# A change to a kernel

A Trainium2 kernel in raw Bass. Each change is traced through the code before it is run; then its result is given, and at the end why.

## The inputs

From the reference program:

~~~python
D_MODEL = 2048
BATCH = 1
SEQ = 256
DEPTH = 2
N_MIXERS = 4
N_REPEAT = max(DEPTH // N_MIXERS, 1)
BLK = 128
NEG = -1e30
EPS = 1e-6
F32 = jnp.float32
REL_BUCKETS = 32
REL_MAX_DIST = 2048
REL_HEADS = 32
MLA_HEADS = 16
MLA_Q_RANK = 512
MLA_KV_RANK = 512
MLA_NOPE = 128
MLA_ROPE = 64
MLA_V = 128
ROPE_THETA = 10000.0
SWA_Q_HEADS = 32
SWA_KV_HEADS = 4
SWA_HEAD_DIM = 64
SWA_WINDOW = 128
DIL_HEADS = 32
DIL_HEAD_DIM = 64
DIL_PAIRS = ((128, 1), (512, 4), (2048, 16))
FOX_HEADS = 16
FOX_HEAD_DIM = 128
D_FF = 5632
CONV_WIDTH = 3
kernel_name = 'hybrid_interleaved_mla_swa_dilated_fox'
_drawn_inputs = setup_inputs
def setup_inputs(seed: int = 0) -> dict:
    key = jax.random.key(seed)
    ks = iter(jax.random.split(key, 32))
    R, D = N_REPEAT, D_MODEL
    def w(shape, fan_in):
        return jax.random.normal(next(ks), shape, F32) * fan_in ** -0.5
    def gain(shape):
        return 1.0 + 0.02 * jax.random.normal(next(ks), shape, F32)
    def small(shape, scale):
        return scale * jax.random.normal(next(ks), shape, F32)
    x = jax.random.normal(next(ks), (BATCH, SEQ, D), F32)
    offset = jax.random.randint(next(ks), (BATCH, 1), 0, 1024, dtype=jnp.int32)
    positions = offset + jnp.arange(SEQ, dtype=jnp.int32)[None, :]
    swa_qkv = (SWA_Q_HEADS + 2 * SWA_KV_HEADS) * SWA_HEAD_DIM
    return {
        'x': x,
        'positions': positions,
        'rel_bias': small((REL_BUCKETS, REL_HEADS), 0.3),
        'norm_mix': gain((DEPTH, D)),
        'norm_ffn': gain((DEPTH, D)),
        'mla_w_in': w((R, D, MLA_Q_RANK + MLA_KV_RANK + MLA_ROPE), D),
        'mla_g_q': gain((R, MLA_Q_RANK)),
        'mla_g_kv': gain((R, MLA_KV_RANK)),
        'mla_w_qb': w((R, MLA_Q_RANK, MLA_HEADS * (MLA_NOPE + MLA_ROPE)), MLA_Q_RANK),
        'mla_w_kvb': w((R, MLA_KV_RANK, MLA_HEADS * (MLA_NOPE + MLA_V)), MLA_KV_RANK),
        'mla_w_o': w((R, MLA_HEADS * MLA_V, D), MLA_HEADS * MLA_V),
        'swa_w_qkv': w((R, D, swa_qkv), D),
        'swa_b_qkv': small((R, swa_qkv), 0.02),
        'swa_sinks': small((R, SWA_Q_HEADS), 0.5),
        'swa_w_o': w((R, SWA_Q_HEADS * SWA_HEAD_DIM, D), SWA_Q_HEADS * SWA_HEAD_DIM),
        'swa_b_o': small((R, D), 0.02),
        'dil_w_qkv': w((R, D, 3 * DIL_HEADS * DIL_HEAD_DIM), D),
        'dil_w_o': w((R, DIL_HEADS * DIL_HEAD_DIM, D), DIL_HEADS * DIL_HEAD_DIM),
        'fox_w_in': w((R, D, 3 * FOX_HEADS * FOX_HEAD_DIM + FOX_HEADS), D),
        'fox_b_f': 2.0 + small((R, FOX_HEADS), 0.5),
        'fox_w_o': w((R, FOX_HEADS * FOX_HEAD_DIM, D), FOX_HEADS * FOX_HEAD_DIM),
        'ffn_w_in': w((DEPTH, D, 2 * D_FF), D),
        'ffn_conv_w': w((DEPTH, CONV_WIDTH, 2 * D_FF), CONV_WIDTH),
        'ffn_conv_b': small((DEPTH, 2 * D_FF), 0.01),
        'ffn_w_out': w((DEPTH, D_FF, D), D_FF),
        'final_norm': gain((D,)),
    }
def setup_inputs(seed=0):
    import zlib
    import numpy as np
    out = dict(_drawn_inputs(seed))
    spreads = {}
    factors = {'norm_mix': 5.507,
     'norm_ffn': 2.704,
     'mla_g_q': 8.0,
     'mla_g_kv': 8.0,
     'swa_b_qkv': 3.205,
     'swa_sinks': 31.234,
     'swa_b_o': 24.264,
     'ffn_conv_b': 5.372,
     'final_norm': 7.424}
    for name, (base, spread) in spreads.items():
        noise = np.random.default_rng([zlib.crc32(name.encode()), seed]).standard_normal(out[name].shape)
        drawn = base * np.exp(spread * noise) if base else spread * noise
        out[name] = __import__('jax').numpy.asarray(drawn.astype(out[name].dtype))
    for name, factor in factors.items():
        out[name] = (out[name] * factor).astype(out[name].dtype)
    return out
~~~

## The kernel

This version passes the check below. Parts that the changes do not touch are left out, as marked.

~~~python
import math
from contextlib import ExitStack
import numpy as np
import concourse.bass as bass
from concourse import mybir
F32 = mybir.dt.float32
F32R = mybir.dt.float32r
I32 = mybir.dt.int32
ALU = mybir.AluOpType
ACT = mybir.ActivationFunctionType
P = 128
T = 256
D = 2048
KT = D // P
FF = 5632
FT = FF // P
RANK = 512
HEADS_A, NOPE, ROPE, VDIM = 16, 128, 64, 128
HEADS_B, KV_B, DH = 32, 4, 64
QKV_B = (HEADS_B + 2 * KV_B) * DH
EPS = 1e-6
NEG = -1e30
THETA = 10000.0
BUCKETS, MAX_DIST, WINDOW = 32, 2048, 128
SLOTS = 4
CH = 1024
EARLY = 3
AHEAD = 8
# ... lines 29 to 34 stand in the diff
CT = 2 * FT
FFN_TURNS = FT // 4
PC_CONVB = PC_CONVW + 2 * 3 * CT
PC_END = PC_CONVB + 2 * CT
class Phase:
    def __init__(self, chunk0, chunks, group0, groups):
        self.c0, self.n, self.g0, self.ng = chunk0, chunks, group0, groups
        self.c1, self.g1 = chunk0 + chunks, group0 + groups
def phases():
    out, c, g = {}, 0, 0
    for name, n, m in (("a_in", 18, 3), ("a_q", 16, 8), ("a_kv", 16, 8), ("a_out", 32, 4),
                       ("f0_in", 176, 22), ("f0_out", 88, 4), ("b_in", 40, 5), ("b_out", 32, 4),
                       ("f1_in", 176, 22), ("f1_out", 88, 4)):
        out[name] = Phase(c, n, g, m)
        c, g = c + n, g + m
    return out, c
PH, CHUNKS = phases()
XP = 8
OP0 = {"x": 0, "lat": 8, "a_out": 10, "f0_in": 14, "f0_out": 25, "b_out": 29, "f1_in": 33}
SQ0 = {"lat": 0, "a_out": 2, "f0_out": 6, "b_out": 10}
NORM_SQ = [None, 1, 2, 6, 10, 14]
UNITS_A, UNITS_B = HEADS_A // 2, HEADS_B // 2
Q_AHEAD = [2 * QCOLS if 2 * k + AHEAD_2 + 1 < 2 * UNITS_A else CH for k in range(UNITS_A)]
def b_count(g):
    first = g.c if g.i is None else g.c + g.k
    n = g + 1 - sum(PH[p].ng for p in ("a_q", "a_out", "f0_out", "b_out") if first > PH[p].g0)
    return n - (PH["b_in"].ng - 1) if first > PH["b_in"].g0 else n
OUT_EARLY = [(0, c) for c in range(6)] + [(1, c) for c in range(6)] + [(0, 6), (0, 7), (1, 6), (1, 7)]
Q0 = PH["b_in"].c0 + 16
def b_banks(g):
    return {PH["b_in"].g0 + 1: 0, PH["b_in"].g0 + 2: 4, PH["b_in"].g0 + 3: 6, PH["b_in"].g0 + 4: 4,
            PH["b_out"].g0: 6, PH["b_out"].g0 + 1: 4}[g]
def attention_banks(ph_out):
    scores = 4 * (ph_out.g0 % 2)
    return scores, 4 - scores, 6 - scores
class Lin:
    def __init__(self, c, k=0, i=None):
        self.c, self.k, self.i = c, k, i
    def __add__(self, d):
        return Lin(self.c + d, self.k, self.i)
    def __sub__(self, d):
        return self + (-d)
    def times(self, m):
        return Lin(self.c * m, self.k * m, self.i)
    def over(self, d):
        assert self.i is None or self.k % d == 0
        return Lin(self.c // d, self.k // d, self.i)
    def mod(self, d):
        assert self.i is None or self.k % d == 0
        return self.c % d
    @property
    def v(self):
        return self.c if self.i is None else self.i * self.k + self.c
def sl(n, size):
    return slice(n.v, n.v + size) if n.i is None else bass.ds(n.v, size)
def repeat(eng, start, end, body):
    if end > start:
        with eng.Fori(start, end) as i:
            body(i)
class Steps:
    def __init__(self, eng, sem):
        self.eng, self.sem, self.n, self.at = eng, sem, 0, None
    def __call__(self, ins):
        ins.then_inc(self.sem, 1)
        self.n += 1
        return ins
    def sync(self):
        self.eng.wait_ge(self.sem, Lin(self.n, *(self.at or ())).v)
    def loop(self, start, end, per, body):
        n0 = self.n
        def inner(i):
            self.n, self.at = n0 - start * per, (per, i)
            body(i)
            assert self.n == n0 - start * per + per, f"steps in the loop: {self.n - n0 + start * per}"
        if end > start:
            repeat(self.eng, start, end, inner)
        self.n, self.at = n0 + (end - start) * per, None
def build(nc, xt, x_rows, final_gain, positions, rel_bias, params, weights, swa_b_v, swa_sinks, c_ident, c_rot, c_invf, c_mask,
          c_onehot, out):
    bias_dram = nc.dram_tensor("bias_rows", [HEADS_B, P, 384], F32, kind="Internal").ap()
    h_dram = nc.dram_tensor("h_rows", [KT, T, P], F32, kind="Internal").ap()
    top = [(nc.sbuf_base + 63) // 64 * 64]
    def region(nbytes):
        at = top[0]
        top[0] += (nbytes + 31) // 32 * 32
        assert top[0] <= nc.sbuf_usable_end, (top[0], nc.sbuf_usable_end)
        return at
    def place(name, shape, dt, at):
        return nc.alloc_sbuf_tensor_at(name, shape, dt, offset=at)
# ... lines 124 to 138 stand in the diff
    rs_col = new("rs_col", [P, 8])
    sqa = new("sqa", [P, T])
    eps = new("eps", [P, 1])
    neg_max = new("neg_max", [P, 2, 4])
    exp_sums = new("exp_sums", [P, 2, 4])
    ri = new("ri", [P, 2, 4])
    sinkc = new("sinkc", [P, HEADS_B])
    nsink = new("nsink", [P, HEADS_B])
    fence = new("fence", [P, 12])
    probs = [place("probs0", [P, 2, 384], F32, r_cg), place("probs1", [P, 2, 384], F32, r_half_b)]
    top[0] = (top[0] + 127) // 128 * 128 + 32
    ra = region(KT * 2 * T * 4)
    op_in = place("op_in", [P, KT, 2, T], F32R, ra)
    yt = place("yt", [P, 2, D], F32, ra)
    gain_row = place("gain_row", [P, D], F32, ra + 2 * D * 4)
    h_blocks = [place(f"h_blocks{b}", [P, 4 * T], F32, ra + 3 * D * 4 + 4 * T * 4 * b) for b in range(2)]
    probs_t = [place("probs_t0", [P, 2, 384], F32, ra), place("probs_t1", [P, 2, 384], F32, ra + 29312)]
    scores_sb = place("scores_sb", [P, 2, 2, 384], F32, ra + 3072)
    st_q = place("st_q", [P, 2, 2, T], F32, ra + 9216)
    st_r = place("st_r", [P, 2, T], F32, ra + 13312)
    st_v = place("st_v", [P, 2, 2, T], F32, ra + 15360)
    mask = place("mask", [P, 384], F32, ra + 19456)
    k_rope = place("k_rope", [P, T], F32, ra + 20992)
    xr = place("xr", [P, 2, T], F32, ra + 22016)
# ... lines 163 to 171 stand in the diff
    op_att = place("op_att", [P, KT, 2, T], F32R, r_o)
    op_lat = place("op_lat", [P, 8, 2, T], F32R, r_o)
    onehot = place("onehot", [BUCKETS + 1, 384], F32, rg + 20480)
    relb = place("relb", [BUCKETS + 1, HEADS_B], F32, rg + 22016)
    q_nope = place("q_nope", [P, HEADS_A, T], F32, rg)
    q_rope = place("q_rope", [P, UNITS_A, T], F32, rg + 16384)
    k_nope = place("k_nope", [P, HEADS_A, T], F32, rg + 24576)
    v_mla = place("v_mla", [P, 2, HEADS_A * VDIM], F32, rg + 40960)
    k_pad = place("k_pad", [P, 2, T], F32, r_o + 25600)
    x_tok = place("x_tok", [P, 2, D], F32, rg)
    diag = place("diag", [P, T], F32, r_o + 25600)
    diag_eps = place("diag_eps", [P, T], F32, r_o + 26624)
    cos = place("cos", [P, T], F32, r_o + 16384)
    sin = place("sin", [P, T], F32, r_o + 17408)
    rot = place("rot", [P, P], F32, r_o + 18432)
    rsq = place("rsq", [P, T], F32, r_o + 18944)
    rsk = place("rsk", [P, T], F32, r_o + 19968)
    sqb = place("sqb", [P, T], F32, r_o + 20992)
    ang = place("ang", [P, T], F32, r_o + 22016)
    turn = place("turn", [P, T], F32, r_o + 23040)
    posi = place("posi", [P, T], I32, r_o + 24064)
    invf = place("invf", [P, 1], F32, r_o + 25088)
    q_win = place("q_win", [P, 2, 4, T], F32, rg)
    k_both = place("k_both", [P, KV_B, T], F32, rg + 8192)
    probs_b = [place(f"probs_b{p}", [P, 2, 384], F32, rg + 12288 + 3072 * p) for p in range(2)]
    probs_tb = [place(f"probs_tb{p}", [P, 2, 384], F32, rg + 18432 + 3072 * p) for p in range(2)]
    scores_b = place("scores_b", [P, 2, 2, 386], F32, r_half_b)
    win_bias = place("win_bias", [P, HEADS_B, T], F32, rg + 24576)
    v_win = cv[:, 2:4, :]
    bvrow = up[:, 0, 2:T + 2]
    ctx = ExitStack()
    with ctx:
        ps = ctx.enter_context(nc.psum_tensor("ps", [P, 8, 512], F32))
        def sem(name):
            return ctx.enter_context(nc.semaphore(name))
        x_in = [sem(f"x_in{q}") for q in range(XP)]
        x_rows_in = [sem(f"x_rows_in{half}") for half in range(2)]
        x_rms = sem("x_rms")
        first_raw = [sem(f"first_raw{q}") for q in range(SLOTS)]
        first_x_hi = sem("first_x_hi")
        first_x_lo = sem("first_x_lo")
        first_hi = sem("first_hi")
        first_lo = sem("first_lo")
        x_diag = sem("x_diag")
        c_in = sem("c_in")
        par_in = sem("par_in")
        conv_in = sem("conv_in")
        rope_in = sem("rope_in")
        mask_in = sem("mask_in")
        bias_out = sem("bias_out")
        win_bias_in = [sem(f"win_bias_in{k}") for k in range(4)]
        sinks_in = sem("sinks_in")
        stored = sem("stored")
        ones_set = sem("ones_set")
        const_set = sem("const_set")
        bias_row_product = sem("bias_row_product")
        brow_ready = sem("brow_ready")
        raw_full = [sem(f"raw_full{s}") for s in range(SLOTS)]
        hi_ready = sem("hi_ready")
        lo_ready = sem("lo_ready")
        chunk_used = sem("chunk_used")
        b_copied = sem("b_copied")
        banks_free = sem("banks_free")
        operand_in_cv = sem("operand_in_cv")
        operand_hi = sem("operand_hi")
        operand_lo = sem("operand_lo")
        squares_added = sem("squares_added")
        norm_sum = sem("norm_sum")
        norm_root_taken = sem("norm_root_taken")
        dve_done = sem("dve_done")
        pool_done = sem("pool_done")
        angle_ready = sem("angle_ready")
        trig_ready = sem("trig_ready")
        k_rope_ready = sem("k_rope_ready")
        k_pad_ready = sem("k_pad_ready")
        rope_rotated = sem("rope_rotated")
        rope_read = sem("rope_read")
        q_ready = sem("q_ready")
        q_rope_ready = sem("q_rope_ready")
        v_ready = sem("v_ready")
# ... lines 252 to 283 left out
        def _(sp):
            def x_tiles(q):
                sp.dma_start(h[:, 2 * q:2 * q + 2, :], xt[:, 2 * q * T:2 * (q + 1) * T]).then_inc(x_in[q], 16)
            def load(n, cols=CH):
# ... lines 288 to 291 left out
            for q in range(SLOTS):
# ... lines 293 to 295 left out
                sp.dma_start(raw[q][:, COLS:CH], weights[rows, COLS:CH]).then_inc(raw_full[q], 16)
# ... lines 297 to 305 left out
            sp.dma_start(par[:, P:PC_END], params[:, P:PC_END]).then_inc(conv_in, 16)
# ... lines 307 to 311 left out
            for k in range(4):
                half, cols = k // 2, slice(k % 2 * CH, (k % 2 + 1) * CH)
# ... lines 314 to 329 left out
        def _(pe):
# ... lines 331 to 341 left out
            def w_chunk(n, op, kt0, first, last, b0, tiles=(0, 1, 2, 3)):
                s = n.mod(SLOTS)
                pe.wait_ge(lo_ready, (n + 1).v)
                for j, m in enumerate(tiles):
                    for k in range(2):
                        c = k * COLS + m * P
                        z = feature_tile(b0 + j, w_hi[s][:, c:c + P], w_lo[s][:, c:c + P],
                                         op[:, kt0 + k, :, :], first and k == 0, last and k == 1)
                return z
            def token_chunk(n, op, kt0, first, last, bank, wcols):
                s = n.mod(SLOTS)
                for half in range(2):
                    t0 = half * P
                    for k in range(2):
                        hi, lo = op[:, kt0 + k, 0, t0:t0 + P], op[:, kt0 + k, 1, t0:t0 + P]
                        o = ps[:, bank + half, 0:T]
                        mm(o, hi, wcols(w_hi[s], k), start=first and k == 0, stop=False)
                        mm(o, hi, wcols(w_lo[s], k), start=False, stop=False)
                        z = mm(o, lo, wcols(w_hi[s], k), start=False, stop=last and k == 1)
# ... lines 361 to 377 left out
            for q in range(SLOTS):
                for k in range(2):
# ... lines 380 to 385 left out
                    for m in range(4):
                        w = slice(k * COLS + m * P, k * COLS + (m + 1) * P)
                        z = feature_tile(m, w_hi[q][:, w], w_lo[q][:, w], op_in[:, 2 * q + k, :, :], q == 0 and k == 0, False)
# ... lines 389 to 400 left out
            for c in range(2):
                n = Lin(ph.c0 + 16 + c)
                pe.wait_ge(lo_ready, (n + 1).v)
                for k in range(8):
                    w = slice(k * P, (k + 1) * P)
                    z = feature_tile(0, w_hi[n.mod(SLOTS)][:, w], w_lo[n.mod(SLOTS)][:, w],
# ... lines 407 to 420 left out
            def q_group(k):
                b0 = 3 * (k + 1).mod(2)
                pe.wait_ge(banks_free, (k + (ph.g0 - 1)).v)
                for c in range(2):
# ... lines 425 to 427 left out
                    for m in range(3):
                        for kt in range(2):
# ... lines 430 to 432 left out
                            mm(o, w_hi[s][:, w], x[:, 0, :], start=c == 0 and kt == 0 and m != 1, stop=False)
                            mm(o, w_lo[s][:, w], x[:, 0, :], start=False, stop=False)
                            z = mm(o, w_hi[s][:, w], x[:, 1, :], start=False, stop=c == 1 and kt == 1 and m != 0)
# ... lines 436 to 564 left out
            groups(PH["f0_out"], op_ffn[0], FT, op_wait(OP0["f0_in"]))
# ... lines 566 to 577 left out
            def narrow_chunk(n, op, kt0, first, last, bank):
                s = n % SLOTS
                pe.wait_ge(lo_ready, n + 1)
                for j in range(4):
                    o = ps[:, bank + j // 2, j % 2 * T:(j % 2 + 1) * T]
                    for k in range(2):
                        w = slice(k * COLS + j * P, k * COLS + (j + 1) * P)
                        mm(o, w_hi[s][:, w], op[:, kt0 + k, 0, :], start=first and k == 0 and j % 2 == 0, stop=False)
                        mm(o, w_lo[s][:, w], op[:, kt0 + k, 0, :], start=False, stop=False)
                        z = mm(o, w_hi[s][:, w], op[:, kt0 + k, 1, :], start=False, stop=last and k == 1 and j % 2 == 1)
# ... lines 588 to 660 left out
            def rows_half(n, kt0, first, last, bank, half):
                s = n % SLOTS
                t = slice(half * P, (half + 1) * P)
                for k in range(2):
                    w = slice(k * COLS, (k + 1) * COLS)
                    hi, lo = op_ffn[1][:, kt0 + k, 0, t], op_ffn[1][:, kt0 + k, 1, t]
                    mm(ps[:, bank + half, :], hi, w_hi[s][:, w], start=first and k == 0, stop=False)
                    mm(ps[:, bank + half, :], hi, w_lo[s][:, w], start=False, stop=False)
                    z = mm(ps[:, bank + half, :], lo, w_hi[s][:, w], start=False, stop=last and k == 1)
# ... lines 670 to 674 left out
            for g in range(4):
# ... lines 676 to 680 left out
                for c in range(FT // 2 if g < 3 else FT // 2 - SLOTS):
                    if g == 0 and c % 2 == 0:
                        pe.wait_ge(operand_lo, OP0["f1_in"] + c // 2 + 1)
                    rows_chunk(ph.c0 + FT // 2 * g + c, 2 * c, c == 0, c == FT // 2 - 1, b0)
            for c in range(FT // 2 - SLOTS, FT // 2):
                pe.wait_ge(lo_ready, CHUNKS - FT // 2 + c + 1)
                z = rows_half(CHUNKS - FT // 2 + c, 2 * c, False, c == FT // 2 - 1, 4, 0)
            z.then_inc(first_rows, 1)
            for c in range(FT // 2 - SLOTS, FT // 2):
                rows_half(CHUNKS - FT // 2 + c, 2 * c, False, c == FT // 2 - 1, 4, 1).then_inc(chunk_used, 1)
        @block.scalar
        def _(act):
            f = nc.scalar.activation
            def split(n, cols=CH):
# ... lines 695 to 700 left out
                f(w_hi[s][:, 0:cols], raw[s][:, 0:cols], ACT.Copy).then_inc(hi_ready, 1)
# ... lines 702 to 720 left out
            act.dma_start(par[:, 0:P], params[:, 0:P]).then_inc(par_in, 16)
# ... lines 722 to 724 left out
            def x_high(m):
                return f(op_in[:, m, 0, :], h[:, m, :], ACT.Copy, scale=par[:, PC_MIX + m:PC_MIX + m + 1])
            for q in range(SLOTS):
# ... lines 728 to 730 left out
                f(w_hi[q][:, 0:COLS], raw[q][:, 0:COLS], ACT.Copy).then_inc(first_hi, 1)
                x_high(2 * q + 1).then_inc(operand_hi, 1)
                act.wait_ge(raw_full[q], 16)
                f(w_hi[q][:, COLS:CH], raw[q][:, COLS:CH], ACT.Copy).then_inc(hi_ready, 1)
# ... lines 735 to 740 left out
            for c in range(AHEAD, ph.n + AHEAD_2):
                split(Lin(c), CH if c < ph.n else 2 * QCOLS)
# ... lines 743 to 852 left out
            def ffn_in(ph, layer, k0):
                def body(i):
                    for j in range(16):
# ... lines 856 to 862 left out
                        if j == 14:
                            op_high(Lin(k0, 1, i), op_ffn[layer][:, sl(Lin(0, 4, i), 4), 0, :])
# ... lines 865 to 870 left out
            residual(PH["f0_out"], FT, OP0["f0_out"])
# ... lines 872 to 933 left out
            for g in range(4):
                for c in range(FT // 2):
                    split(Lin(ph.c0 + AHEAD + FT // 2 * g + c))
# ... lines 937 to 953 left out
        def _(dve):
            v = nc.vector
            done = Steps(dve, dve_done)
            def split(n, cols=CH):
# ... lines 958 to 961 left out
                v.tensor_tensor(w_lo[s][:, 0:cols], raw[s][:, 0:cols], w_hi[s][:, 0:cols].bitcast(F32),
# ... lines 963 to 965 left out
            def col(n):
                return par[:, sl(n, 1)]
# ... lines 968 to 978 left out
            def x_low(m):
                return v.scalar_tensor_tensor(op_in[:, m, 1, :], h[:, m, :], par[:, PC_MIX + m:PC_MIX + m + 1],
                                              op_in[:, m, 0, :].bitcast(F32), ALU.mult, ALU.subtract)
            def half_low(q, cols):
                return v.tensor_tensor(w_lo[q][:, cols], raw[q][:, cols], w_hi[q][:, cols].bitcast(F32), ALU.subtract)
            dve.wait_ge(par_in, 16)
            for q in range(SLOTS):
# ... lines 986 to 993 left out
                half_low(q, slice(COLS, CH)).then_inc(lo_ready, 1)
# ... lines 995 to 1061 left out
            for c in range(AHEAD, ph.n + AHEAD_2):
                split(Lin(c), CH if c < ph.n else 2 * QCOLS)
# ... lines 1064 to 1232 left out
            def ffn_in(ph, layer, k0):
                def body(i):
                    for j in range(16):
# ... lines 1236 to 1244 left out
                        if j == 12:
                            done(conv(layer, cv, Lin(FT, 4, i)))
# ... lines 1247 to 1250 left out
                        if j == 15:
                            operand(Lin(k0, 1, i), op_ffn[layer], Lin(0, 4, i))
# ... lines 1253 to 1261 left out
            residual(PH["f0_out"], FT, OP0["f0_out"], PC_MIX + KT)
# ... lines 1263 to 1403 left out
            for g in range(4):
                for c in range(FT // 2):
                    split(Lin(ph.c0 + AHEAD + FT // 2 * g + c))
# ... lines 1407 to 1409 left out
                    if c == 17 and g < 3:
                        dve.wait_ge(h_rows_in[g], 2 * 16)
                        dve.wait_ge(chunk_used, ph.c0 + FT // 2 * (g + 1))
# ... lines 1413 to 1574 left out
def kernel(**inputs):
# ... lines 1576 to 1580 left out
    params = np.zeros((PC_END, P), np.float32)
    params[0:PC_END0] = rows("norm_mix", "norm_ffn", "final_norm", "mla_g_q", "mla_g_kv", "swa_b_qkv", "swa_b_o")
    params[PC_CONVW:] = rows("ffn_conv_w", "ffn_conv_b")
    stream = np.zeros((CHUNKS, P, CH), np.float32)
    def fill(chunk, w, cols, width=COLS):
        kts = w.shape[0] // P
        per = CH // COLS if width != 2 * ROPE else CH // width
# ... lines 1588 to 1613 left out
    arrays = {
# ... lines 1615 to 1620 left out
        "weights": stream.reshape(CHUNKS * P, CH),
# ... lines 1622 to 1632 left out
~~~

## The check

Each version is built for the chip and then run in the instruction-level simulator with its race detector on. The run must end, and the outputs must be finite and agree with the reference within bounds. A version can fail by a data race, a semaphore race, a deadlock, NaN or inf, wrong values, a read of memory that it has not written, or a refusal by the build. The simulator fills memory that was never written with NaN and refuses most reads of bytes that still belong to an earlier tile.

## Change 1, to the kernel above

~~~diff
--- before.py
+++ after.py
@@ -29,6 +29,8 @@
 AHEAD_2 = 6
 QCOLS = 2 * (NOPE + ROPE)
 COLS = 512
+SLOT_STEP = 4 * CH + 16
+TILE_STEP = 2 * T + 4
 PC_MIX, PC_FFN, PC_FIN, PC_GQ, PC_GKV, PC_BQKV, PC_BO = 0, 32, 64, 80, 84, 88, 108
 PC_END0 = 124
 PC_CONVW = 128
@@ -124,15 +126,16 @@
     def new(name, shape, dt=F32):
         return place(name, shape, dt, region(int(np.prod(shape[1:])) * 4))
     raw = [new(f"raw{s}", [P, CH]) for s in range(SLOTS)]
-    w_hi = [new(f"w_hi{s}", [P, CH], F32R) for s in range(SLOTS)]
-    w_lo = [new(f"w_lo{s}", [P, CH], F32R) for s in range(SLOTS)]
+    r_hi, r_lo = region(SLOTS * SLOT_STEP), region(SLOTS * SLOT_STEP)
+    w_hi = [place(f"w_hi{s}", [P, CH], F32R, r_hi + s * SLOT_STEP) for s in range(SLOTS)]
+    w_lo = [place(f"w_lo{s}", [P, CH], F32R, r_lo + s * SLOT_STEP) for s in range(SLOTS)]
     h = new("h", [P, KT, T])
     r_half_b, r_cg = region(4 * T * 4), region(4 * T * 4)
     half_b = place("half_b", [P, 4, T], F32, r_half_b)
     cg = place("cg", [P, 4, T], F32, r_cg)
     cv = new("cv", [P, 4, T])
     up = new("up", [P, 4, T + 2])
-    par = new("par", [P, 7 * P])
+    par = new("par", [P, PC_END])
     ident = new("ident", [P, P])
     ones = new("ones", [P, P])
     inv_rms = new("inv_rms", [P, T])
@@ -163,9 +166,10 @@
     xc = place("xc", [P, 2, T], F32, ra + 24064)
     xk = place("xk", [P, T], F32, ra + 26112)
     brow = place("brow", [HEADS_B, 384], F32, ra + 27136)
-    rg = region(FT * 2 * T * 4 + 64)
+    rg = region(FT * TILE_STEP * 4 + 16)
     r_o = rg + 57344
-    op_ffn = [place("op_ffn0", [P, FT, 2, T], F32R, rg), place("op_ffn1", [P, FT, 2, T], F32R, rg + 64)]
+    op_ffn = [place(f"op_ffn{k}", [P, FT, TILE_STEP], F32R, rg + 16 * k)[:, :, 0:2 * T].rearrange("p k (s t) -> p k s t", s=2)
+              for k in range(2)]
     y_sums = new("y_sums", [P, 4, 2])
     y_rest = new("y_rest", [P, 2])
     y_rs = new("y_rs", [P, 2])
~~~

### Trace

1. The hunks in order.
 - Constants: SLOT_STEP = 4*1024+16 = 4112 bytes; TILE_STEP = 2*256+4 = 516 elements = 2064 bytes.
 - `w_hi`, `w_lo`: eight separate regions become two regions of 4*4112 bytes, with slots placed 4112 apart.
 - `par`: 7*P = 896 columns become PC_END columns.
 - `rg`: its size becomes FT*TILE_STEP*4+16. `op_ffn` changes from two [P, FT, 2, T] tensors at rg and rg+64 to padded tensors at rg and rg+16, viewed through a slice and a rearrange.
 - No semaphore, PSUM bank, loop or wait changes.

2. Weight slots: does any slot overlap its neighbour or leave its region? A slot holds CH*4 = 4096 bytes. Slots start at 0, 4112, 8224 and 12336, and the last ends at 16432. The region is 16448 = 514*32 bytes, so nothing is rounded away. Each slot leaves 16 bytes unused. The names `w_hi[s]` and `w_lo[s]` and their [P, CH] shape stay, so `f(w_hi[s][:, 0:cols], raw[s][:, 0:cols], ACT.Copy)` and `mm(o, w_hi[s][:, w], ...)` touch the same elements. No access reaches the gap. Lifetimes are per slot as before.

3. Is a start at a multiple of 16 legal for these operands? F32R elements are 4 bytes, and 4112, 2064 and 16 are all multiples of 4. The Trainium skill's SBUF page asks an operand to start at a multiple of its element size. The padded steps satisfy that for ScalarE, VectorE and TensorE alike. Earlier placements used 32-byte multiples. The printed lines show no 32-byte demand from `nc.alloc_sbuf_tensor_at`; its own checks are not visible.

4. `par`: CT = 88, PC_CONVB = 128 + 2*3*88 = 656, PC_END = 656 + 176 = 832. The two loads are `par[:, 0:P]` and `par[:, P:PC_END]`, which together cover 0..831, the whole new tensor. Could a reader use columns 832..895? The last conv bias column is PC_CONVB + 2*CT - 1 = 831, and the mix, FFN and gain columns lie under 124. `params = np.zeros((PC_END, P), ...)` gives no source for higher columns. Nothing printed loses its column.

5. Space is close, so it is added in bytes from the aligned base.
 - raw 16384; hi and lo 2*16448 = 32896 (49280); h 16384 (65664).
 - half_b and cg 8192 (73856); cv 4096 (77952); up 4*258*4 = 4128 (82080).
 - par 3328 (85408); ident and ones 1024 (86432); inv_rms 1024 (87456).
 - rs_col 32, sqa 1024, eps 32, neg_max, exp_sums and ri 96, sinkc and nsink 256, fence 64: 88960.
 - `top[0]` rounds to 128, and 88960 = 695*128; plus 32 gives 88992 (for a base that is a multiple of 128).
 - ra 32768 (121760).
 - rg: 44*516*4 + 16 = 90832, rounded to 90848 (212608).
 - y_sums, y_rest and y_rs 96: 212704.

6. The same sum before the change: the point ahead of rounding is 89088 = 696*128, so ra starts at 89120; with 32768, 90176 and 96 it ends at 212160. The growth is 544 bytes. The skill's SBUF page gives 224 KiB less 16 KiB of descriptor scratch, about 208 KiB = 212992. The new end leaves 288 bytes less whatever `nc.sbuf_base` takes up. That base is not printed. The space fits on a base of up to 256 (in 64-byte steps, with at most a 64-byte rounding effect), so this is a residual risk and not a shown failure.

7. The `op_ffn` view: a tensor [P, 44, 516] is sliced to [:, :, 0:512], then split as "(s t)" with s=2. That gives steps 516, 256 and 1 with counts 44, 2 and 256. A tile's hi half is elements 0..255 and its lo half 256..511, and the four pad elements are never named. Dim 0 remains the partition, with step one row of 44*516 elements. `op_ffn[1][:, kt0 + k, 0, t]` still indexes four dims. The matmul operand `op[:, kt0 + k, :, :]` is 2 runs of 256 with step 256, so it is still contiguous over 512 columns.

8. The dynamic write: `op_ffn[layer][:, sl(Lin(0, 4, i), 4), 0, :]`. At i=0 it covers tiles 0..3 (bytes 0, 2064, 4128, 6192); at i=5 tiles 20..23 (first byte 41280); at i=10 tiles 40..43 (82560 up to 43*2064 = 88752). Each has shape [P, 4, 256] with step 516 in place of 512. VectorE's low half goes through the same view. Readers go through the same list object, so writer and reader agree on bytes. Tile 43 of layer 1 ends at 16 + 88752 + 2048 = 90816, inside 90832.

9. Overlays of rg: `op_att` at rg+57344 ends at 90112, inside. The early aliases `cos` through `diag_eps` end at r_o+27648, also inside. Tile borders did move, so could a progressive wait now free too little? `win_bias` covers rg+24576..57344. Its upper end fell in tile 27 before (57344/2048 = 28) and is in tile 27 now (27.78). If it is loaded in quarters, their ends 32768, 40960 and 49152 also keep last tiles 15, 19 and 23. A wait counted on ascending reads of `op_ffn[0]` would therefore still cover every tile below. The DMA's own wait is left out.

10. The other direction: ascending writes now reach some byte offsets one tile earlier. In `op_ffn[0]`, offset 24576 is entered by tile 11 (22704..24752), where it was tile 12; offset 57344 is entered by tile 27 (55728..57776), where it was 28. The overlays there are `k_nope` or `win_bias`, and `op_lat` or `op_att`. The f0_in and f1_in products take a residual that depends on the completed a_out or b_out, whose matmuls are the last readers of `op_att`; the attention tensors are consumed before that. A one-tile shift thus meets no live reader along the dependency. The exact waits of that chain are left out.

11. `half_b` and `cg` stay adjacent, since r_half_b is followed by r_cg with 4096-byte regions. `scores_b` needs 2*2*386*4 = 6176 of their 8192 bytes. The ra overlays are relative to ra and end within 32768: `probs_t1` at 29312 + 3072 = 32384.

12. Forecast: no data, order or value fault follows from the printed lines. The riskiest new access is the dynamic slice into the padded `op_ffn` view, closed by `[:, :, 0:2 * T].rearrange("p k (s t) -> p k s t", s=2)`, which writer and reader share. The main remaining doubt is a build refusal over 288 bytes of space or 16-byte placement. A pass is expected.

Verdict before the run: it passes the check (chance of passing: 85 in 100).

### Result

The version was refused by the build.

~~~text
AssertionError: SBUF tensor w_hi1_54 offset=37008 not aligned to 32
  line 1634, in kernel: build(nc, *args, y)
  line 130, in build: w_hi = [place(f"w_hi{s}", [P, CH], F32R, r_hi + s * SLOT_STEP) for s in range(SLOTS)]
  line 125, in place: return nc.alloc_sbuf_tensor_at(name, shape, dt, offset=at)
~~~

## Trying a fix

The message refuses `w_hi1_54` because its offset 37008 is not a multiple of 32: 37008 = 1156*32 + 16. The traceback passes through `place` at line 125 from line 130. `r_hi` is 32896, a multiple of 32, and `SLOT_STEP = 4 * CH + 16` adds 4112, which leaves 16 over. Slot 3 and the same slots of `w_lo` would fail alike. The change moved these tensors from 32-byte `region` starts to hand-placed steps. While each slot is placed by hand, the repair supplies a step that is a multiple of 32 and still leaves a gap: 4128. The same slip stands in `rg + 16 * k`: `op_ffn1` would start 16 past a multiple of 32. It becomes 32, and the region needs 32 spare bytes. `TILE_STEP` is a step inside one tensor and stays.

~~~diff
--- before.py
+++ after.py
@@ -30,5 +30,5 @@
 QCOLS = 2 * (NOPE + ROPE)
 COLS = 512
-SLOT_STEP = 4 * CH + 16
+SLOT_STEP = 4 * CH + 32
 TILE_STEP = 2 * T + 4
 PC_MIX, PC_FFN, PC_FIN, PC_GQ, PC_GKV, PC_BQKV, PC_BO = 0, 32, 64, 80, 84, 88, 108
@@ -167,7 +167,7 @@
     xk = place("xk", [P, T], F32, ra + 26112)
     brow = place("brow", [HEADS_B, 384], F32, ra + 27136)
-    rg = region(FT * TILE_STEP * 4 + 16)
+    rg = region(FT * TILE_STEP * 4 + 32)
     r_o = rg + 57344
-    op_ffn = [place(f"op_ffn{k}", [P, FT, TILE_STEP], F32R, rg + 16 * k)[:, :, 0:2 * T].rearrange("p k (s t) -> p k s t", s=2)
+    op_ffn = [place(f"op_ffn{k}", [P, FT, TILE_STEP], F32R, rg + 32 * k)[:, :, 0:2 * T].rearrange("p k (s t) -> p k s t", s=2)
               for k in range(2)]
     y_sums = new("y_sums", [P, 4, 2])
~~~

Every placed start is now a multiple of 32. The message's offset puts the base at 37008 - 4112 - 16384 = 16512. The two weight regions grow by 128 bytes together; the operand region stays 90848 after rounding. The end becomes 16512 + 212832 = 229344, which is 32 below 224 KiB, so space is tight if the usable end is lower. The padded view with a dynamic slice is still untested, but writers and readers share it. A pass is likely. Chance of passing: 82 in 100.

The patched version passed the check.

The pass confirms that 32-byte starts satisfy the builder and that an end of 229344 fits; the patched version was not run on a chip. The patch cures the fault for the check and adds no order. It gives up the 16-byte shift: slots and `op_ffn1` now shift by 32. The 2064-byte tile step stays. The `rg + 16 * k` fault was read from the code; no run met it alone.

## Why change 1 failed

The rule comes from the message: `alloc_sbuf_tensor_at` tests the start offset of each tensor that it places. Before the change these lines were protected because `new` takes every start from `region`, which pads each size to 32 bytes, and because `op_ffn1` stood at `rg + 64`. A step inside one tensor, such as `TILE_STEP`, is not a placement, so the test does not apply to it.

On a chip. The build refuses this version, so no program exists and nothing reaches a chip.

The trace in hindsight. Step 3 went wrong. It tested 4112, 2064 and 16 against the element size and put the allocator aside with "its own checks are not visible". Operand start alignment and tensor placement are two rules, and the first was used to pass the second.

The printed code pointed at 32: `region` rounds with `(nbytes + 31) // 32 * 32`, the start of `ra` is rounded to 128 and then moved by 32, and the explicit offsets printed from before the change, such as `ra + 29312`, are multiples of 32. Step 3 saw that habit and did not treat it as a requirement. Step 12 named 16-byte placement as a doubt, yet a pass was forecast at 85.

Space, the other doubt of step 12, was not the fault. The patched version takes 128 bytes more than the refused one and still fits.

To carry over. When a change places tensors at explicit SBUF offsets with `alloc_sbuf_tensor_at` called as here, reduce each start modulo 32, since the builder refuses any other; operand alignment to the element size does not settle it, while a step inside one placed tensor is not held to it.
